# A change to a kernel

A Trainium2 kernel in Tile for eight cores. Each change is traced through the code before it is run; then its result is given, and at the end why.

## The inputs

From the reference program:

~~~python
D_MODEL = 1024
BATCH = 1
SEQ = 2048
DEPTH = 1
N_MIXERS = 4
MIXER_WIDTH = D_MODEL // 4
D_MIX = N_MIXERS * MIXER_WIDTH
SGU_HEADS = 4
SGU_CHUNK = 128
S5_GROUP = 16
S5_GROUPS = MIXER_WIDTH // S5_GROUP
S5_STATE = 64
S5_DT_MIN = 1e-3
S5_DT_MAX = 1e-1
LRU_HEADS = 4
LRU_CONV = 4
LRU_C = 8.0
FOX_HEADS = 4
FOX_HEAD_DIM = MIXER_WIDTH // FOX_HEADS
ATTN_BLOCK = 128
D_FF = 4 * D_MODEL
RMS_EPS = 1e-6
D_IN_PROJ = 8 * MIXER_WIDTH + FOX_HEADS
kernel_name = "hybrid_parallel_heads_sgu_s5_rglru_fox"
_first_inputs = setup_float32
_narrow_inputs = setup_float32
~~~

The reference program's inputs, by name, type and shape, before any split over the cores:

~~~text
x: bfloat16 [1, 2048, 1024]
norm1_g: bfloat16 [1, 1024]
w_in: bfloat16 [1, 1024, 2052]
sgu_norm_g: bfloat16 [1, 256]
sgu_w: bfloat16 [1, 4, 128, 128]
sgu_b: bfloat16 [1, 4, 128]
s5_lambda_re: bfloat16 [1, 16, 64]
s5_lambda_im: bfloat16 [1, 16, 64]
s5_log_dt: bfloat16 [1, 16]
s5_b_re: bfloat16 [1, 16, 64, 16]
s5_b_im: bfloat16 [1, 16, 64, 16]
s5_c_re: bfloat16 [1, 16, 16, 64]
s5_c_im: bfloat16 [1, 16, 16, 64]
s5_d: bfloat16 [1, 256]
s5_glu_w: bfloat16 [1, 256, 256]
s5_glu_b: bfloat16 [1, 256]
lru_conv_w: bfloat16 [1, 4, 256]
lru_conv_b: bfloat16 [1, 256]
lru_wa: bfloat16 [1, 4, 64, 64]
lru_ba: bfloat16 [1, 4, 64]
lru_wx: bfloat16 [1, 4, 64, 64]
lru_bx: bfloat16 [1, 4, 64]
lru_lambda: bfloat16 [1, 256]
fox_fgate_b: bfloat16 [1, 4]
mix_norm_g: bfloat16 [1, 1024]
w_out: bfloat16 [1, 1024, 1024]
norm2_g: bfloat16 [1, 1024]
w_mlp_in: bfloat16 [1, 1024, 4096]
w_mlp_out: bfloat16 [1, 4096, 1024]
final_g: bfloat16 [1024]
~~~

## The kernel

This version passes the check below. Parts that the changes do not touch are left out, as marked.

~~~python
import numpy as np
import ml_dtypes
import concourse.bass as bass
from concourse import mybir
from concourse.libnrt import PhysicalAddress, get_dma_mask_from_physical, logical_to_physical_core_id
BF = mybir.dt.bfloat16
F32 = mybir.dt.float32
AF = mybir.ActivationFunctionType
ALU = mybir.AluOpType
AX = mybir.AxisListType
EIGHT = ("core_a", "core_b", "hbm")
G8 = [list(range(8))]
EPS = 1e-6
NEG = -1.0e30
TWO_PI = 6.2831850
ONE2 = float(np.uint32(0x3F803F80).view(np.float32))
def input_shard_spec():
    return {
        "x": (None, EIGHT, None),
        "s5_lambda_re": (None, EIGHT, None),
        "s5_lambda_im": (None, EIGHT, None),
        "s5_log_dt": (None, EIGHT),
        "s5_b_re": (None, EIGHT, None, None),
        "s5_b_im": (None, EIGHT, None, None),
        "s5_c_re": (None, EIGHT, None, None),
        "s5_c_im": (None, EIGHT, None, None),
        "s5_d": (None, EIGHT),
    }
# ... lines 29 to 48 left out
    def __init__(self, make, parent=None):
        self.make, self.parent, self.real = make, parent, None
    def get(self):
        if self.real is None:
            self.real = self.make() if self.parent is None else self.make(self.parent.get())
        return self.real
    def __getitem__(self, key):
        return Lazy(lambda t: t[key], self)
    def __getattr__(self, name):
        if name not in ("rearrange", "unsqueeze", "broadcast_to", "bitcast"):
            raise AttributeError(name)
        return lambda *a, **k: Lazy(lambda t: getattr(t, name)(*a, **k), self)
    def root(self):
        return self if self.parent is None else self.parent.root()
def real(x):
    return x.get() if isinstance(x, Lazy) else x
class Pools:
    def __init__(self, pool):
        self.pool = pool
    def tile(self, shape, dt, **kw):
        t = Lazy(lambda: self.pool.tile(shape, dt, **kw))
        t.tag, t.bufs = kw.get("tag"), kw.get("bufs", 1)
        return t
class Step:
    def __init__(self, eng, run, outs, ins, name, func=None):
        self.eng, self.run, self.outs, self.ins, self.name, self.func = eng, run, outs, ins, name, func
        self.result = None
class Steps:
    def __init__(self, warm):
        self.steps, self.warm = [], warm
    def add(self, eng, run, outs=(), ins=(), name="", func=None):
        self.steps.append(Step(eng, run, list(outs), list(ins), name, func))
        return self.steps[-1]
    def issue(self, order):
        before = None
        for i in order if order is not None else range(len(self.steps)):
            if i < 0:
                self.warm(i, i != before)
            else:
                st = self.steps[i]
                st.result = st.run()
            before = i
class Engine:
    def __init__(self, steps, eng, name):
        self._steps, self._eng, self._name = steps, eng, name
    def __getattr__(self, op):
        def call(*a, **k):
            def run():
                return getattr(self._eng, op)(*[real(x) for x in a], **{n: real(x) for n, x in k.items()})
            outs = [x for x in a[:1]] + [k[n] for n in ("accum_out",) if n in k]
            ins_ = [x for x in a[1:]] + [x for n, x in k.items() if n != "accum_out"]
            func = next((str(x) for x in a if isinstance(x, AF)), None)
            return self._steps.add(self._name, run, outs, ins_, op, func)
        return call
ORDER = None
LAST = None
def kernel(tc, ins, outs):
    global LAST
    nc = tc.nc
    V, S, T, P, SY = nc.vector, nc.scalar, nc.tensor, nc.gpsimd, nc.sync
# ... lines 109 to 115 left out
    with es:
# ... lines 117 to 125 left out
        def mm(shape, dt=F32, name="mm"):
            return psM.tile(shape, dt, name=name, tag="mm")
        def sm(shape, dt=F32, name="sm"):
            return psS.tile(shape, dt, name=name, tag="sm")
        def st(shape, dt=F32, name="st"):
            return psA.tile(shape, dt, name=name, tag="st")
        def pt_(shape, dt=F32, name="pt"):
            return psB.tile(shape, dt, name=name, tag="pt")
        def po_(shape, dt=F32, name="po"):
            return psO.tile(shape, dt, name=name, tag="po")
        man = es.enter_context(tc.manual_schedule(engines={mybir.EngineType.PE, mybir.EngineType.DVE, mybir.EngineType.Activation, mybir.EngineType.SP}))
        chain = []
        def dep(later, earlier):
            tc.add_manual_dep(later.ins, earlier.ins.name,
                              mybir.DependencyInfo(mybir.DependencyClass.Sync, mybir.DependencyReason.DATA),
                              reason="pace")
        def paced(out, in_, depth=3, after=None):
            i = SY.dma_start(out, in_)
            if len(chain) >= depth:
                dep(i, chain[-depth])
            if after is not None:
                dep(i, after)
            chain.append(i)
            return i
        def flat(ap):
            return ap.flatten()
        xt = pers.tile([128, 2, 1024], BF, name="xt")
# ... lines 153 to 155 left out
        ident = pers.tile([128, 128], BF, name="ident")
        S.dma_start(ident[:], ident_d[:])
        grow = sb.tile([8, 128], BF, name="grow")
        S.dma_start(grow[:], flat(ins["norm1_g"][:]).rearrange("(r f) -> r f", f=128))
        lre = sb.tile([128, 1], BF, name="lre")
        lim = sb.tile([128, 1], BF, name="lim")
        ldt = sb.tile([128, 1], BF, name="ldt")
        grid = sb.tile([128, 145], F32, name="grid")
        w_in = ins["w_in"][0].rearrange("(k p) n -> p k n", p=128)
        win = winp.tile([128, 8, 2052], BF, name="win")
# ... lines 166 to 173 left out
        bfb = sb.tile([128, 4], BF, name="bfb")
        lamc = sb.tile([128, 2], BF, name="lamc")
        braw = sb.tile([128, 2, 16], BF, name="braw")
        craw = sb.tile([32, 2, 2, 64], BF, name="craw")
        drow = sb.tile([32, 1], BF, name="drow")
        oneh = pers.tile([128, 24], F32, name="oneh")
# ... lines 180 to 196 left out
        NV = 36
        vrow = sb.tile([NV, 128], BF, name="vrow")
# ... lines 199 to 204 left out
        masks = sb.tile([128, 512], BF, name="masks")
        SY.dma_start(masks[:], masks_d[bass.ds(pid, 1), :, :].rearrange("o p f -> (o p) f"))
        wg = sb.tile([128, 2, 2, 128], BF, name="wg")
# ... lines 208 to 212 left out
        sgw = sb.tile([128, 4, 128], BF, name="sgw")
        SY.dma_start(sgw[:], ins["sgu_w"][0].rearrange("h t s -> t h s"))
        sgg = sb.tile([128, 256], BF, name="sgg")
        SY.dma_start(sgg[:], ins["sgu_norm_g"][0:1, :].broadcast_to([128, 256]))
        glw = sb.tile([128, 2, 256], BF, name="glw")
        SY.dma_start(glw[:], ins["s5_glu_w"][0].rearrange("(k p) n -> p k n", p=128))
        glb = sb.tile([1, 256], BF, name="glb")
        SY.dma_start(glb[:], ins["s5_glu_b"][0:1, :])
        onec = pers.tile([128, 1], F32, name="onec")
        V.memset(onec[:], 1.0)
        mhalf = pers.tile([128, 2], F32, name="mhalf")
        V.memset(mhalf[:], -0.5)
        onesb = pers.tile([128, 128], BF, name="onesb")
        V.memset(onesb[:], 1.0)
        triu = sb.tile([128, 128], BF, name="triu")
        P.affine_select(triu[:], onesb[:], [[1, 128]], ALU.is_ge, 0.0, base=0, channel_multiplier=-1)
        kaug = sb.tile([98, 8, 256], BF, name="kaug")
        qaug = sb.tile([98, 8, 128], BF, name="qaug")
        vaug = sb.tile([128, 8, 2, 80], BF, name="vaug")
        ust = sb.tile([128, 2052], BF, name="ust")
        mx = sb.tile([128, 8, 4], F32, name="mx")
        s5s = sb.tile([128, 2, 130], BF, name="s5s")
        P.memset(vaug[:, :, :, 64:65], 1.0)
        gt = sb.tile([128, 16, 32], BF, name="gt")
        ca = sb.tile([128, 2, 17, 32], BF, name="ca")
        wst = sb.tile([128, 2, 16, 32], BF, name="wst")
        bbb = sb.tile([128, 2, 32], BF, name="bbb")
# ... lines 240 to 245 left out
        def warm(kind, new):
            if new:
                wps[kind] = (po_, sm, mm, st, pt_)[-1 - kind]([128, 256], F32, "wps")
            w = real(wps[kind])
            T0.matmul(w[:], lhsT=onesb[:], rhs=onesb[:].unsqueeze(1).broadcast_to([128, 2, 128]), start=True, stop=True)
        steps = Steps(warm)
        LAST = steps
        T0, V0, S0, P0, sb0 = T, V, S, P, sb
        T, V, S, P = (Engine(steps, e, n) for e, n in ((T, "PE"), (V, "DVE"), (S, "ACT"), (P, "POOL")))
        sb = Pools(sb0)
        def lazy_ps(f, tag, bufs):
            def tile(shape, dt=F32, name=tag):
                t = Lazy(lambda: f(shape, dt, name))
                t.tag, t.bufs = "ps_" + tag, bufs
                return t
            return tile
        ps0 = (mm, sm, st, pt_, po_)
        mm, sm, st, pt_, po_ = (lazy_ps(f, n, c) for f, n, c in ((mm, "mm", 2), (sm, "sm", 1), (st, "st", 2), (pt_, "pt", 2), (po_, "po", 1)))
        def exchange(stream, outs_, sends):
            def run():
                o = [real(x) for x in outs_]
                with tc.collective(replica_groups=G8, shared_outs=o, sems=1, stream=stream) as cc:
                    inc = 0
                    for dst, src, kw in sends:
                        inc += cc.remote_dma_broadcast_einops(real(dst), real(src), remote_sem=cc.sems[0], **kw)
                    cc.wait_inc(cc.sems[0], inc, acquire=o)
            return steps.add("CC", run, list(outs_), [x for _, x, _ in sends], stream)
        junk = pers.tile([128, 1024], BF, name="junk")
        junk2 = sb.tile([128, 256], BF, name="junk2")
        hx = sb.tile([128, 2, 1024], BF, name="hx", tag="hx")
        def rstd(ssn, n, name):
            r = sb.tile([128, n], F32, name=name + "_r")
            V.tensor_scalar(r[:], ssn, EPS, None, ALU.add)
            P.tensor_tensor(r[:], r[:], mhalf[:, 0:n], ALU.pow)
            return r
        def f32copy(src, shape, name):
            t = sb.tile(shape, F32, name=name)
            V.tensor_copy(t[:], src)
            return t
        ss1 = sb.tile([128, 2], F32, name="ss1")
# ... lines 286 to 289 left out
        def clear(tile):
            def run():
                i = P0.memset(tile[:], 0.0)
                tc.add_manual_dep(i.ins, r1p.result.ins.name,
                                  mybir.DependencyInfo(mybir.DependencyClass.NoSync, mybir.DependencyReason.DATA), reason="after norm1")
                return i
            steps.add("POOL", run, [tile[:]], [r1[1][:]], "memset")
# ... lines 297 to 299 left out
        dtt = sb.tile([128, 1], F32, name="dtt")
# ... lines 301 to 303 left out
        g1 = sb.tile([128, 8], F32, name="g1")
        V.tensor_copy(g1[:], pg1[:])
        thp = sb.tile([128, 1], F32, name="thp")
        V.tensor_scalar(thp[:], limf[:], dtt[:], 1.0 / (2.0 * np.pi), ALU.mult, ALU.mult)
        tph = sb.tile([128, 2, 145], F32, name="tph")
# ... lines 309 to 311 left out
        rnd = sb.tile([128, 2, 145], F32, name="rnd")
        MAGIC = 12582912.0
# ... lines 314 to 317 left out
        sc = sb.tile([128, 2, 145], F32, name="sc")
        S.activation(sc[:], tph[:], AF.Sin, scale=TWO_PI)
        hT = sb.tile([128, 8, 256], BF, name="hT")
# ... lines 321 to 334 left out
        xdt = sb.tile([128, 1], F32, name="xdt")
        V.tensor_tensor(xdt[:], lref[:], dtt[:], ALU.mult)
        magt = sb.tile([128, 17], F32, name="magt")
        S.activation(magt[:], grid[:, 0:17], AF.Exp, scale=xdt[:])
        den = sb.tile([128, 1], F32, name="den")
# ... lines 340 to 344 left out
        fyl = sb.tile([128, 10], F32, name="fyl")
        V.tensor_copy(fyl[:, 8:10], lamc[:])
        fy = fyl[:, 0:8].rearrange("p (b h) -> p b h", b=2)
        src_k = sb.tile([64, 2, 4, 256], BF, name="src_k")
        src_q = sb.tile([64, 2, 4, 128], BF, name="src_q")
        src_v = sb.tile([128, 2, 4, 2, 64], BF, name="src_v")
        def proj(lo):
            pk = mm([128, 256], name="pk")
            for k in range(8):
                T.matmul(pk[:], lhsT=win[:, k, lo:lo + 128], rhs=hT[:, k, :], start=k == 0, stop=k == 7)
            return pk
        def do_k(t):
            pk = proj(1536 + 128 * t)
            for hh in range(2):
                half = pk[64 * hh:64 * hh + 64, :]
                if t == 0:
                    S.copy(src_k[:, :, hh, :], half.unsqueeze(1).broadcast_to([64, 2, 256]))
                else:
                    V.tensor_copy(src_k[:, 0, 2 + hh, :], half)
            if t == 1:
                V.tensor_copy(src_k[:, 1, 2:4, :], src_k[:, 0, 2:4, :])
        def do_v(b):
            pvv = mm([128, 260], name="pvv")
            for k in range(8):
                T.matmul(pvv[:], lhsT=hT[:, k, 128 * b:128 * b + 128], rhs=win[:, k, 1792:2052], start=k == 0, stop=k == 7)
            V.tensor_tensor(fy[:, b, :], pvv[:, 256:260], bfb[:], ALU.add)
            pv4 = pvv[:, 0:256].rearrange("p (h c) -> p h c", h=4)
            V.tensor_copy(src_v[:, 0, :, b, :], pv4)
            return pv4
        def do_q(t):
            pq = proj(1280 + 128 * t)
            for hh in range(2):
                src = pq[64 * hh:64 * hh + 64, :].rearrange("p (b f) -> p b f", b=2)
                if t == 1:
                    V.tensor_scalar(src_q[:, :, 2 * t + hh, :], src, 0.125, None, ALU.mult)
                else:
                    S.mul(src_q[:, :, 2 * t + hh, :], src, 0.125)
        pvA = do_v(0)
        pvB = do_v(1)
        fa = sb.tile([128, 10], F32, name="fa")
        V.scalar_tensor_tensor(fa[:], fyl[:], -1.0, fyl[:], ALU.mult, ALU.max)
        fm = sb.tile([128, 10], F32, name="fm")
        V.tensor_scalar(fm[:], fyl[:], -1.0, 0.0, ALU.mult, ALU.max)
        fe = sb.tile([128, 10], F32, name="fe")
        S.activation(fe[:], fa[:], AF.Exp, scale=-1.0)
        fl = sb.tile([128, 10], F32, name="fl")
# ... lines 391 to 395 left out
        ar = sb.tile([128, 17], F32, name="ar")
        ai = sb.tile([128, 17], F32, name="ai")
# ... lines 398 to 400 left out
        fspl = sb.tile([128, 10], F32, name="fspl")
        V.tensor_tensor(fspl[:], fm[:], fl[:], ALU.add)
        fp3 = sb.tile([128, 3, 8], BF, name="fp3")
        frem = sb.tile([128, 2, 8], F32, name="frem")
# ... lines 405 to 417 left out
        fcum = sb.tile([128, 16], F32, name="fcum")
        ftot = sb.tile([128, 4], F32, name="ftot")
# ... lines 420 to 422 left out
        fall = sb.tile([128, 8, 4], F32, name="fall")
# ... lines 424 to 426 left out
        nre = sb.tile([128, 1], F32, name="nre")
        V.tensor_scalar(nre[:], ar[:, 1:2], -1.0, None, ALU.add)
        fac = sb.tile([128, 4], F32, name="fac")
# ... lines 430 to 434 left out
        bb = sb.tile([128, 2, 16], F32, name="bb")
        btmp = sb.tile([128, 2, 16], F32, name="btmp")
# ... lines 437 to 440 left out
        def halves():
            for g in range(2):
                yield slice(64 * g, 64 * g + 64), slice(16 * g, 16 * g + 16)
        def cmul(dst, base, n, negate_im, E, tname):
            t = [sb.tile([128, 17, 16], F32, name="cm%d" % j, tag=tname[j]) for j in range(4)]
# ... lines 446 to 453 left out
            for pp, cs in halves():
# ... lines 455 to 457 left out
                else:
                    E.tensor_tensor(dst[pp, 1, 0:n, cs], t[2][pp, 0:n, :], t[3][pp, 0:n, :], ALU.add)
        cmul(wst, bb, 16, False, P, ("tau", "ix", "la", "ti"))
        cz = sb.tile([128, 2, 16], F32, name="cz")
        for pp, cs in halves():
# ... lines 463 to 465 left out
        fmask = sb.tile([128, 8, 4], F32, name="fmask")
        foff = sb.tile([128, 4], F32, name="foff")
        V.tensor_tensor(fmask[:], fall[:], oneh[:, 8:16].unsqueeze(2).broadcast_to([128, 8, 4]), ALU.mult)
        V.tensor_reduce(foff[:], fmask[:].rearrange("p r h -> p h r"), AX.X, ALU.add)
        ncc = sb.tile([128, 2, 4], F32, name="ncc")
        V.tensor_tensor(ncc[:], fcum[:, 0:8].rearrange("p (b h) -> p b h", b=2), foff[:].unsqueeze(1).broadcast_to([128, 2, 4]), ALU.add)
        c3 = sb.tile([128, 2, 2, 4, 3], BF, name="c3")
        rem1 = sb.tile([128, 2, 4], F32, name="rem1")
        rem2 = sb.tile([128, 2, 4], F32, name="rem2")
        def dup(t):
            return t[:].unsqueeze(2).broadcast_to([128, 2, 2, 4])
# ... lines 477 to 484 left out
        cx = sb.tile([128, 2, 260], BF, name="cx")
        hsrc = sb.tile([128, 2, 4], BF, name="hsrc")
# ... lines 487 to 490 left out
        hall = sb.tile([128, 8, 2, 4], BF, name="hall")
# ... lines 492 to 494 left out
        src_c = sb.tile([24, 256], BF, name="src_c")
        V.tensor_copy(src_c[:], pc3[:].rearrange("p b f -> p (b f)"))
        exchange("qkv", [kaug[:], qaug[:], vaug[:]], [
            (kaug[0:64], src_k[:].rearrange("p a h f -> p (a h) f"), dict(rearrange="R p S f -> S p R f")),
            (vaug[:, :, :, 0:64], src_v[:].rearrange("p a h b c -> p (a h) b c"), dict(rearrange="R p S b c -> S p R b c")),
            (qaug[0:64], src_q[:].rearrange("p a h f -> p (a h) f"), dict(rearrange="R p S f -> S p R f")),
            (kaug[64:67], src_c[:], dict(rearrange="R (S j) f -> S j R f", sizes={"j": 3})),
        ])
        exchange("halo", [hall[:]], [
            (hall[:], hsrc[:], dict(repeat="R p t f -> S p R t f")),
        ])
        src_u = sb.tile([32, 8, 256], BF, name="src_u")
        for t in range(2):
            pu = proj(512 + 128 * t)
            for s_ in range(4):
                if t == 1:
                    V.tensor_copy(src_u[:, 4 * t + s_, :], pu[32 * s_:32 * s_ + 32, :])
                else:
                    S.copy(src_u[:, 4 * t + s_, :], pu[32 * s_:32 * s_ + 32, :])
        exchange("u", [ust[:]], [(ust[32 * q:32 * q + 32, q:q + 2048], src_u[:], dict(rearrange="R a S f -> S a (R f)")) for q in range(4)])
        pv = po_([128, NV], BF, name="pv")
        T.transpose(pv[:], vrow[:], ident[0:NV, 0:NV])
        vt = pers.tile([128, NV], F32, name="vt")
        V.tensor_copy(vt[:], pv[:])
        wT = sb.tile([128, 2, 4, 128], BF, name="wT")
        for c in range(2):
            pw = (sm if c == 0 else po_)([128, 4, 128], BF, name="pw")
            for m in range(4):
                T.transpose(pw[:, m, :], wst[:, c, 12 - 4 * m:16 - 4 * m, :].rearrange("p a b -> p (a b)"), ident[:])
            S.copy(wT[:, c], pw[:])
        drf = f32copy(drow[:], [32, 1], "drf")
        ddiag = sb.tile([32, 32], BF, name="ddiag")
        V.tensor_scalar(ddiag[:], ident[0:32, 0:32], drf[:], None, ALU.mult)
        pg = sm([32, 16, 32], name="pg")
        T.matmul(pg[:], lhsT=bbb[:, 0, :], rhs=ca[:, 0, 0:16, :], start=True, stop=False)
        T.matmul(pg[:], lhsT=bbb[:, 1, :], rhs=ca[:, 1, 0:16, :], start=False, stop=False)
        T.matmul(pg[:, 0, :], lhsT=ident[0:32, 0:32], rhs=ddiag[:], start=False, stop=True)
        gtm = sb.tile([32, 16, 32], BF, name="gtm")
        S.copy(gtm[:], pg[:])
        for q in range(4):
            V.tensor_copy(gt[32 * q:32 * q + 32, 3 - q:16, :], gtm[:, 0:13 + q, :])
        rho = sb.tile([128, 128], F32, name="rho")
        V.tensor_copy(rho[:], magt[:, 16:17].broadcast_to([128, 128]))
        sp2 = sb.tile([128, 4], F32, name="sp2")
        V.tensor_scalar(sp2[:, 0:2], fspl[:, 8:10], 2.0, None, ALU.mult)
        V.tensor_scalar(sp2[:, 2:4], fspl[:, 8:10], -4.0, None, ALU.mult)
        hb = sb.tile([128, 4], F32, name="hb")
        V.tensor_scalar(hb[:], vt[:, BA:BA + 4], 0.5, None, ALU.mult)
        cdiag = sb.tile([128, 4, 2, 128], BF, name="cdiag")
        for k in range(4):
            for t in range(2):
                P.tensor_scalar(cdiag[:, k, t, :], ident[:], vt[:, CW + 2 * k + t:CW + 1 + 2 * k + t], 0.0, ALU.mult, ALU.add)
        kf = kaug[:].rearrange("p r f -> p (r f)")
        src_o = sb.tile([128, 8, 64], BF, name="src_o")
        gate = []
        def s_chunk(i, c0):
            tot = (2 * i + 2) * 128
            cw = min(512, tot - c0)
            ps = st([128, 512], name="ps")
            last = c0 + cw == tot
            T.matmul(ps[:, 0:cw], lhsT=qaug[0:67, i, :], rhs=kf[0:67, c0:c0 + cw], start=True, stop=not last)
            if last:
                T.matmul(ps[:, cw - 256:cw], lhsT=ident[:], rhs=masks[:, 0:256], start=False, stop=True)
            gate.append(V.tensor_reduce(mx[:, i, c0 // 512:c0 // 512 + 1], ps[:, 0:cw], AX.X, ALU.max, negate=True))
        chunks = [(i, c0) for i in range(8) for c0 in range(0, (2 * i + 2) * 128, 512)]
        s_next = iter(chunks)
        def s_steps(n):
            for _ in range(n):
                s_chunk(*next(s_next))
        def attn_shift(i0, n):
            nm = sb.tile([128, n], F32, name="nm%d" % i0)
            V.tensor_reduce(nm[:], mx[:, i0:i0 + n, :], AX.X, ALU.min)
            mh = sb.tile([128, n, 2], BF, name="mh%d" % i0)
            V.tensor_copy(mh[:, :, 0], nm[:])
            V.tensor_tensor(mh[:, :, 1], nm[:], mh[:, :, 0], ALU.subtract)
            return mh
        def attn_shift2(i0, n, mh):
            pm = sm([2, n, 128], BF, name="pm")
            for j in range(n):
                T.transpose(pm[:, j, :], mh[:, j, :], ident[:])
            V.tensor_copy(qaug[96:98, i0:i0 + n, :], pm[:])
        pTs = {}
        def p_st(i, c0):
            nk = 2 * i + 2
            if c0 == 0:
                pTs[i] = sb.tile([128, 16, 128], BF, name="pT", tag="pT", bufs=2)
            cn = min(4, nk - c0)
            ps = pt_([128, 512], name="pst")
            for j in range(c0, c0 + cn):
                last = j >= nk - 2
                o = ps[:, (j - c0) * 128:(j - c0) * 128 + 128]
                T.matmul(o, lhsT=kf[0:98, j * 128:j * 128 + 128], rhs=qaug[0:98, i, :], start=True, stop=not last)
                if last:
                    mc = 256 + 128 * (j - nk + 2)
                    T.matmul(o, lhsT=ident[:], rhs=masks[:, mc:mc + 128], start=False, stop=True)
            S.activation(pTs[i][:, c0:c0 + cn, :], ps[:, 0:cn * 128].rearrange("p (j f) -> p j f", f=128), AF.Exp)
        def p_pv(po, g, i, c0):
            nk = 2 * i + 2
            for j in range(c0, min(c0 + 4, nk)):
                T.matmul(po[:, g, :], lhsT=pTs[i][:, j, :], rhs=vaug[:, j // 2, j % 2, 0:65], start=j == 0, stop=j == nk - 1)
        def attn_p(i0, n):
            po = po_([128, 4, 65], name="po")
            for g in range(n):
                for c0 in range(0, 2 * (i0 + g) + 2, 4):
                    p_st(i0 + g, c0)
                    p_pv(po, g, i0 + g, c0)
            rs = sb.tile([128, n], F32, name="rs%d" % i0)
            V.reciprocal(rs[:], po[:, 0:n, 64])
            V.tensor_tensor(src_o[:, i0:i0 + n, :], po[:, 0:n, 0:64], rs[:].unsqueeze(2).broadcast_to([128, n, 64]), ALU.mult)
        ynT = pers.tile([128, 8, 256], BF, name="ynT")
        gg = sb.tile([128, 2, 256], BF, name="gg")
        ga = sb.tile([128, 2, 512], BF, name="ga")
        def do_gate(t):
            pc = proj(1024 + 128 * t)
            S.activation(gg[:, t, :], pc[:], AF.Gelu_apprx_tanh)
        def do_a(b):
            pa = mm([128, 512], name="pa")
            for k in range(8):
                T.matmul(pa[:], lhsT=hT[:, k, 128 * b:128 * b + 128], rhs=win[:, k, 0:512], start=k == 0, stop=k == 7)
                if k in (3, 7):
                    s_steps(1)
            S.activation(ga[:, b, :], pa[:], AF.Gelu_apprx_tanh)
        do_gate(0)
        do_gate(1)
        s_steps(2)
        hm = sb.tile([128, 8, 8], F32, name="hm")
        ohp = oneh[:, 0:8].unsqueeze(2).broadcast_to([128, 8, 8])
        V.tensor_tensor(hm[:], hall[:].rearrange("p r t f -> p r (t f)"), ohp, ALU.mult)
        hsel = sb.tile([128, 8], F32, name="hsel")
        V.tensor_reduce(hsel[:], hm[:].rearrange("p r f -> p f r"), AX.X, ALU.add)
        V.tensor_copy(cx[:, :, 0:4], hsel[:].rearrange("p (t f) -> p t f", t=2))
        xc = sb.tile([128, 2, 256], BF, name="xc")
        for t in range(2):
            pc = mm([128, 256], name="pcv")
            for k in range(4):
                T.matmul(pc[:], lhsT=cdiag[:, k, t, :], rhs=cx[:, t, 1 + k:257 + k], start=k == 0, stop=k == 3)
            S.activation(xc[:, t, :], pc[:], AF.Identity, bias=vt[:, CB + t:CB + 1 + t])
        tr_ = sb.tile([128, 2, 256], F32, name="tr_", tag="L0")
        trs = sb.tile([128, 2], F32, name="trs")
        ti_ = sb.tile([128, 2, 256], F32, name="ti_", tag="ti")
        tau = sb.tile([128, 2, 256], F32, name="tau", tag="tau")
        la = sb.tile([128, 2, 256], F32, name="la", tag="la")
        lsum = sb.tile([128, 2, 2], F32, name="lsum")
        for t in range(2):
            pg2 = mm([128, 2, 256], name="pg2")
            for j in range(2):
                T.matmul(pg2[:, j, :], lhsT=wg[:, j, t, :], rhs=xc[:, t, :], start=True, stop=True)
            S.activation(tr_[:, t, :], pg2[:, 0, :], AF.Tanh, bias=hb[:, t:t + 1], scale=0.5, accum_out=trs[:, t:t + 1])
            S.activation(ti_[:, t, :], pg2[:, 1, :], AF.Tanh, bias=hb[:, 2 + t:3 + t], scale=0.5)
            S.activation(tau[:, t, :], tr_[:, t, :], AF.Tanh, bias=sp2[:, t:t + 1], scale=sp2[:, t:t + 1])
        s_steps(2)
        vv = sb.tile([128, 2, 128], F32, name="vv", tag="ca3")
        pvs = mm([128, 2, 128], name="pvs")
        for c in range(2):
            for m in range(4):
                T.matmul(pvs[:, c, :], lhsT=wT[:, c, m, :], rhs=ust[:, 4 * m + 3:4 * m + 3 + 16 * 127 + 1:16], start=m == 0, stop=m == 3)
        S.copy(vv[:], pvs[:])
        rt = sb.tile([128, 2, 128], F32, name="rt", tag="ca0")
        t5 = sb.tile([128, 2, 128], F32, name="t5", tag="ca1")
        cosB = cosT.unsqueeze(1).broadcast_to([128, 2, 128])
        sinB = sinT.unsqueeze(1).broadcast_to([128, 2, 128])
        V.tensor_tensor(rt[:], vv[:], cosB, ALU.mult)
        V.tensor_tensor(t5[:], vv[:], sinB, ALU.mult)
        V.tensor_tensor(rt[:, 0, :], rt[:, 0, :], t5[:, 1, :], ALU.add)
        V.tensor_tensor(rt[:, 1, :], rt[:, 1, :], t5[:, 0, :], ALU.subtract)
        rs5 = sb.tile([128, 2, 128], F32, name="rs5", tag="ca2")
        for c in range(2):
            V.tensor_tensor_scan(rs5[:, c, :], rho[:], rt[:, c, :], 0.0, ALU.mult, ALU.add)
        V.tensor_tensor(rt[:], rs5[:], cosB, ALU.mult)
        V.tensor_tensor(t5[:], rs5[:], sinB, ALU.mult)
        V.tensor_tensor(s5s[:, 0, 1:129], rt[:, 0, :], t5[:, 1, :], ALU.subtract)
        V.tensor_tensor(s5s[:, 1, 1:129], rt[:, 1, :], t5[:, 0, :], ALU.add)
        s_steps(2)
        do_a(0)
        mh0 = attn_shift(0, 4)
        pY = sm([128, 16, 32], name="pY")
        for m in range(4):
            l = ust[:, 4 * m + 3:4 * m + 3 + 16 * 127 + 1:16]
            T.matmul(pY[:, 4 * m:16, :], lhsT=l, rhs=gt[:, 0:16 - 4 * m, :], start=m == 0, stop=False)
        for c in range(2):
            T.matmul(pY[:], lhsT=s5s[:, c, 0:128], rhs=ca[:, c, 1:17, :], start=False, stop=c == 1)
        ysrc = sb.tile([128, 512], BF, name="ysrc")
        S.activation(ysrc[:], pY[:].rearrange("p i c -> p (i c)"), AF.Gelu_apprx_tanh)
        yrec = sb.tile([128, 2, 8, 32], BF, name="yrec")
        exchange("yb", [yrec[:]], [(yrec[:, b], ysrc[b::2, :], dict(rearrange="R (S a) (i c) -> S (a i) R c", sizes={"a": 8, "i": 16})) for b in range(2)])
        do_a(1)
        attn_shift2(0, 4, mh0)
        s_steps(2)
        mh4 = attn_shift(4, 2)
        sq = sb.tile([128, 2, 256], F32, name="sq", tag="sq")
        S.activation(sq[:], tau[:], AF.Sqrt, scale=0.25)
        for t in range(2):
            S.activation(la[:, t, :], tr_[:, t, :], AF.Exp, bias=sp2[:, 2 + t:3 + t], scale=sp2[:, 2 + t:3 + t])
        trt = sb.tile([128, 2], F32, name="trt")
        V.scalar_tensor_tensor(trt[:], trs[:], 256.0, sp2[:, 2:4], ALU.add, ALU.mult)
        S.activation(lsum[:, 0, :], trt[:], AF.Exp)
        ix = sb.tile([128, 2, 256], F32, name="ix", tag="ix")
        P.tensor_scalar(ti_[:], ti_[:], 1.0, 1.0, ALU.add, ALU.mult)
        P.tensor_tensor(ix[:], ti_[:], xc[:], ALU.mult)
        attn_shift2(4, 2, mh4)
        s_steps(1)
        lh = sb.tile([128, 2, 256], F32, name="lh", tag="tau")
        lb = ti_
        def lru_b():
            P.tensor_tensor(ix[:], sq[:], ix[:], ALU.mult)
            V.scalar_tensor_tensor(lb[:], la[:], 1.0, ix[:], ALU.add, ALU.mult)
        def lru_scan():
            for t in range(2):
                V.tensor_tensor_scan(lh[:, t, :], la[:, t, :], lb[:, t, :], 0.0, ALU.mult, ALU.add)
                V.tensor_copy(lsum[:, 1, t:t + 1], lh[:, t, 255:256])
        lall = sb.tile([128, 8, 4], F32, name="lall")
        def lru_send():
            exchange("lru", [lall[:]], [
                (lall[:], lsum[:].rearrange("p a b -> p (a b)"), dict(repeat="R p f -> S p R f")),
            ])
        wo = pers.tile([128, 8, 1024], BF, name="wo")
        wm1 = [pers.tile([128, 8, 2048], BF, name="wm1a")]
        w1 = ins["w_mlp_in"][0].rearrange("(k p) n -> p k n", p=128)
        fgb = pers.tile([128, 1024], BF, name="fgb")
        wm1S = ExitStack()
        def load_wm1(half):
            for cg in range(8 * half, 8 * half + 8):
                lo = 256 * (cg % 8)
                for k4 in range(2):
                    paced(wm1[half][:, 4 * k4:4 * k4 + 4, lo:lo + 256], w1[:, 4 * k4:4 * k4 + 4, 256 * cg:256 * cg + 256], depth=2)
        def load_a():
            w_out = ins["w_out"][0].rearrange("(k p) n -> p k n", p=128)
            for k2 in range(4):
                paced(wo[:, 2 * k2:2 * k2 + 2, :], w_out[:, 2 * k2:2 * k2 + 2, :], depth=2, after=gate[0].result if k2 == 0 else None)
            load_wm1(0)
        def load_b():
            winS.close()
            wm1p = wm1S.enter_context(tc.sbuf_pool(name="wm1p", bufs=1, side="right", reuse_waits="tile"))
            wm1.append(wm1p.tile([128, 8, 2048], BF, name="wm1b"))
            load_wm1(1)
            SY.dma_start(fgb[:], ins["final_g"][:].unsqueeze(0).broadcast_to([128, 1024]))
        steps.add("SP", load_a, [wo[:]], [mx[:, 0, 0:1]], "load_a")
        steps.add("SP", load_b, [win[:, :, :]], [wo[:]], "load_b")
        lru_b()
        attn_p(0, 4)
        lru_scan()
        lru_send()
        s_steps(20 - len(gate))
        mh6 = attn_shift(6, 2)
        psg = sm([128, 4, 128], BF, name="psg")
        for h in range(4):
            T.transpose(psg[:, h, :], sgw[:, h, :], ident[:])
        sgT = sb.tile([128, 4, 128], BF, name="sgT")
        S.copy(sgT[:], psg[:])
        P.affine_select(sgT[:], sgT[:], [[0, 4], [1, 128]], ALU.is_ge, 0.0, base=0, channel_multiplier=-1)
        ssv = sb.tile([128, 2], F32, name="ssv")
        for b in range(2):
            S.activation(junk[:, 0:256], ga[:, b, 256:512], AF.Square, scale=1.0 / 16, accum_out=ssv[:, b:b + 1])
        rv = rstd(ssv[:], 2, "nv")
        attn_shift2(6, 2, mh6)
        vn = sb.tile([128, 4, 2, 64], BF, name="vn")
        ya = sb.tile([128, 2, 256], BF, name="ya")
        def sgu_v():
            for b in range(2):
                V.scalar_tensor_tensor(vn[:, :, b, :], ga[:, b, 256:512].rearrange("p (h c) -> p h c", h=4), rv[:, b:b + 1],
                                       sgg[:].rearrange("p (h c) -> p h c", h=4), ALU.mult, ALU.mult)
        def sgu_mix():
            px = mm([128, 4, 2, 64], name="px")
            for h in range(4):
                T.matmul(px[:, h], lhsT=sgT[:, h, :], rhs=vn[:, h, :, :], start=True, stop=True)
            for h in range(4):
                V.scalar_tensor_tensor(ya[:, :, 64 * h:64 * h + 64], px[:, h], vt[:, SGB + h:SGB + 1 + h], ga[:, :, 64 * h:64 * h + 64], ALU.add, ALU.mult)
        gst = {}
        def group_ss(y, name, amp=1.0):
            ss = sb.tile([128, 2], F32, name=name + "_ss")
            for b in range(2):
                S.activation(junk[:, 0:256], y[:, b, :], AF.Square, scale=amp / 16, accum_out=ss[:, b:b + 1])
            gst[name] = rstd(ss[:], 2, name)
        def group_out(y, cblk, name, amp=1.0, perm=False):
            r = gst[name]
            yb = sb.tile([128, 2, 256], BF, name=name + "_yb", tag="g_yb")
            for b in range(2):
                V.tensor_scalar(yb[:, b, :], y[:, b, :], r[:, b:b + 1], amp, ALU.mult, ALU.mult)
            pt = sm([128, 2, 2, 128], BF, name=name + "_pt")
            for b in range(2):
                for t in range(2):
                    T.transpose(pt[:, t, b, :], yb[:, b, 128 * t:128 * t + 128], ident[:])
            for t in range(2):
                g = vt[:, MG + cblk + t:MG + 1 + cblk + t]
                if perm:
                    S.mul(ynT[:, cblk + t, :].rearrange("p (a b i) -> p b a i", b=2, i=16), pt[:, t].rearrange("p b (a i) -> p b a i", i=16), g)
                else:
                    S.mul(ynT[:, cblk + t, :], pt[:, t].rearrange("p b f -> p (b f)"), g)
        lend = sb.tile([128, 2, 8], F32, name="lend")
        lpk = sb.tile([128, 2, 8], F32, name="lpk")
        hin = sb.tile([128, 2], F32, name="hin")
        yc = sb.tile([128, 2, 256], F32, name="yc", tag="L0")
        ycb = sb.tile([128, 2, 256], BF, name="ycb")
        s2 = sb.tile([128, 2, 256], BF, name="s2")
        ssc = sb.tile([128, 2], F32, name="ssc")
        rcb = sb.tile([128, 2, 2], BF, name="rcb")
        def lru_fin():
            for t in range(2):
                V.tensor_tensor_scan(lend[:, t, :], lall[:, :, t], lall[:, :, 2 + t], 0.0, ALU.mult, ALU.add)
            for t in range(2):
                V.scalar_tensor_tensor(lpk[:, t, :], lend[:, t, :], 1.0, oneh[:, 0:8], ALU.mult, ALU.mult, accum_out=hin[:, t:t + 1])
            for t in range(2):
                V.tensor_tensor_scan(yc[:, t, :], la[:, t, :], lb[:, t, :], hin[:, t:t + 1], ALU.mult, ALU.add)
            P.tensor_tensor(ycb[:], yc[:], gg[:], ALU.mult)
            S.activation(s2[:], ycb[:], AF.Square, scale=1.0 / 16)
        def lru_norm():
            pss = sm([128, 2], name="pss")
            for b in range(2):
                for t in range(2):
                    T.matmul(pss[:, b:b + 1], lhsT=s2[:, t, 128 * b:128 * b + 128], rhs=onesb[:, 0:1], start=t == 0, stop=t == 1)
            gst["rc"] = rstd(pss[:], 2, "rc")
        def lru_norm2():
            rc = gst["rc"]
            V.tensor_copy(rcb[:, 0, :], rc[:])
            V.tensor_tensor(rcb[:, 1, :], rc[:], rcb[:, 0, :], ALU.subtract)
            pR = sm([128, 256], name="pR")
            for b in range(2):
                for j in range(2):
                    T.matmul(pR[:, 128 * b:128 * b + 128], lhsT=rcb[:, j, b:b + 1].broadcast_to([128, 128]), rhs=ident[:], start=j == 0, stop=j == 1)
            for t in range(2):
                V.scalar_tensor_tensor(ynT[:, 4 + t, :], ycb[:, t, :], vt[:, MG + 4 + t:MG + 5 + t], pR[:], ALU.mult, ALU.mult)
        yrf = yrec[:].rearrange("p b r c -> p b (r c)")
        ybT = sb.tile([128, 2, 2, 128], BF, name="ybT")
        yg = sb.tile([128, 2, 256], F32, name="yg", tag="tau")
        tg = sb.tile([128, 2, 256], F32, name="tg", tag="ix")
        def glu1():
            pyt = sm([128, 2, 2, 128], BF, name="pyt")
            for b in range(2):
                for t in range(2):
                    T.transpose(pyt[:, b, t, :], yrf[:, b, 128 * t:128 * t + 128], ident[:])
            S.copy(ybT[:], pyt[:])
        def glu2():
            pgl = mm([128, 2, 256], name="pgl")
            for b in range(2):
                for t in range(2):
                    T.matmul(pgl[:, b, :], lhsT=ybT[:, b, t, :], rhs=glw[:, t, :], start=t == 0, stop=False)
                T.matmul(pgl[:, b, :], lhsT=onesb[0:1, :], rhs=glb[:], start=False, stop=True)
            S.activation(tg[:], pgl[:], AF.Tanh, scale=0.5)
        def glu3():
            V.scalar_tensor_tensor(yg[:], tg[:], 1.0, yrf, ALU.add, ALU.mult)
            group_ss(yg, "gb_", 0.5)
        sgu_v()
        sgu_mix()
        group_ss(ya, "ga_")
        attn_p(4, 2)
        lru_fin()
        lru_norm()
        glu1()
        lru_norm2()
        glu2()
        group_out(ya, 0, "ga_")
        glu3()
        attn_p(6, 2)
        yd = sb.tile([128, 2, 256], BF, name="yd")
        exchange("yd", [yd[:]], [
            (yd[:].rearrange("p b (h c) -> p (b h) c", h=4), src_o[:], dict(rearrange="R p S f -> S p R f")),
        ])
        group_out(yg, 2, "gb_", amp=0.5, perm=True)
        x2f = pers.tile([128, 2, 1024], F32, name="x2f")
        x2b = sb.tile([128, 2, 1024], BF, name="x2b", tag="hx")
        h2T = pers.tile([128, 8, 256], BF, name="h2T")
        pws = {}
        for b in range(2):
            for n in range(2):
                pw = (st if b == 0 else pt_)([128, 512], name="pwo")
                cs = slice(512 * n, 512 * n + 512)
                T.matmul(pw[:], lhsT=ident[:], rhs=xt[:, b, cs], start=True, stop=False)
                for k in (0, 1, 4, 5, 2, 3):
                    T.matmul(pw[:], lhsT=ynT[:, k, 128 * b:128 * b + 128], rhs=wo[:, k, cs], start=False, stop=False)
                pws[b, n] = pw
        ssd = sb.tile([128, 2], F32, name="ssd")
        S.activation(junk[:, 0:256], yd[:, 0, :], AF.Square, scale=1.0 / 16, accum_out=ssd[:, 0:1])
        V.scalar_tensor_tensor(junk2[:], yd[:, 1, :], 1.0 / 256, yd[:, 1, :], ALU.mult, ALU.mult, accum_out=ssd[:, 1:2])
        rd = rstd(ssd[:], 2, "rd")
        ydn = sb.tile([128, 2, 256], BF, name="ydn")
        for b in range(2):
            V.tensor_scalar(ydn[:, b, :], yd[:, b, :], rd[:, b:b + 1], None, ALU.mult)
        for b in range(2):
            pdt = (sm if b == 0 else mm)([128, 2, 128], BF, name="pdt")
            for t in range(2):
                T.transpose(pdt[:, t, :], ydn[:, b, 128 * t:128 * t + 128], ident[:])
            for t in range(2):
                g = vt[:, MG + 6 + t:MG + 7 + t]
                if b == 1:
                    V.tensor_scalar(ynT[:, 6 + t, 128 * b:128 * b + 128], pdt[:, t], g, None, ALU.mult)
                else:
                    S.mul(ynT[:, 6 + t, 128 * b:128 * b + 128], pdt[:, t], g)
        for b in range(2):
            for n in range(2):
                pw = pws[b, n]
                cs = slice(512 * n, 512 * n + 512)
                for k in range(6, 8):
                    T.matmul(pw[:], lhsT=ynT[:, k, 128 * b:128 * b + 128], rhs=wo[:, k, cs], start=False, stop=k == 7)
                if n == 0:
                    V.tensor_copy(x2b[:, b, cs], pw[:])
                else:
                    S.copy(x2b[:, b, cs], pw[:])
        for b in range(2):
            for n in range(2):
                pt = (mm if n == 0 else po_)([128, 4, 128], BF, name="pt2")
                for k in range(4):
                    kk = n * 4 + k
                    T.transpose(pt[:, k, :], x2b[:, b, kk * 128:kk * 128 + 128], ident[:])
                if n == 0:
                    g = vt[:, N2:N2 + 4].unsqueeze(2).broadcast_to([128, 4, 128])
                    V.tensor_tensor(h2T[:, 0:4, b * 128:b * 128 + 128], pt[:], g, ALU.mult)
                else:
                    for k in range(4, 8):
                        S.mul(h2T[:, k, b * 128:b * 128 + 128], pt[:, k - 4, :], vt[:, N2 + k:N2 + k + 1])
        for b in range(2):
            for n in range(2):
                V.tensor_copy(x2f[:, b, 512 * n:512 * n + 512], pws[b, n][:])
        phs = []
        for m in range(4):
            ph = (sm, mm, mm, po_)[m]([128, 256], name="ph")
            phs.append(ph)
        for k4 in range(2):
            for m in range(4):
                for k in range(4 * k4, 4 * k4 + 4):
                    T.matmul(phs[m][:], lhsT=wm1[0][:, k, 128 * m:128 * m + 128], rhs=h2T[:, k, :], start=k == 0, stop=k == 7)
        steps.issue(ORDER)
        T, V, S, P = T0, V0, S0, P0
        mm, sm, st, pt_, po_ = ps0
        mixs.close()
        late = es.enter_context(tc.sbuf_pool(name="late", bufs=1, reuse_waits="tile"))
        w2 = ins["w_mlp_out"][0].rearrange("(k p) n -> p k n", p=128)
        w2t = []
        for m in range(32):
            wt = late.tile([128, 1024], BF, name="wt%d" % m)
            w2t.append(wt)
        sb = late
        ss2 = sb.tile([128, 2], F32, name="ss2")
        rsq = sb.tile([128, 2], F32, name="rsq")
        hid = sb.tile([128, 32, 256], BF, name="hid")
        for m in range(32):
            paced(w2t[m][:], w2[:, m, :])
        for m in range(32):
            ph = real(phs[m]) if m < 4 else mm([128, 256], name="ph")
            for k in range(8 if m >= 4 else 0):
                T.matmul(ph[:], lhsT=wm1[m // 16][:, k, 128 * (m % 16):128 * (m % 16) + 128], rhs=h2T[:, k, :], start=k == 0, stop=k == 7)
            rl = sb.tile([128, 256], BF, name="rl", bufs=6)
            S.activation(rl[:], ph[:], AF.Relu)
            V.tensor_tensor(hid[:, m, :], rl[:], rl[:], ALU.mult)
            if m in (8, 10):
                b = (m - 8) // 2
                S.activation(junk[:], x2f[:, b, :], AF.Square, scale=1.0 / 32, accum_out=ss2[:, b:b + 1])
            if m == 12:
                V.tensor_scalar(rsq[:], ss2[:], EPS, None, ALU.add)
                V.reciprocal(rsq[:], rsq[:])
        wm1S.close()
        gatp = es.enter_context(tc.sbuf_pool(name="gatp", bufs=1, side="right", reuse_waits="tile"))
        gats = [gatp.tile([128, 7, 1024], BF, name="gat%d" % b) for b in range(2)]
        out_v = outs[0][0].rearrange("(r b p) d -> b p r d", p=128, b=2)
        def send_to_first(cc, b, cols, sems):
            for arm in tc.SwitchCoreId([mybir.EngineType.Pool, mybir.EngineType.SP]):
                rank = arm.logical % 8
                phys = [logical_to_physical_core_id(arm.logical - rank + r, arm.node_id_4, trn_type="TRN2") for r in range(8)]
                ways = [get_dma_mask_from_physical(p, phys[0]) for p in phys]
                first = PhysicalAddress.from_phys(phys[0], node_id=arm.node_id_4)
                if rank > 0:
                    for (lo, hi), sem in zip(cols, sems):
                        cc.remote_dma(gats[b][:, rank - 1, lo:hi], osbs[b][:, lo:hi], remote_sem=sem,
                                      pid=first.pnc, routing_id=first.rid, dma_engine_mask=ways[rank])
                else:
                    if b == 0:
                        cc.wait_entry_barrier(synchronizes=[gats[0][:]])
                    SY.dma_start(out_v[b][:, 0, :], osbs[b][:])
                    for (lo, hi), sem in zip(cols, sems):
                        cc.wait_inc(sem, sum(bin(w).count("1") for w in ways[1:]), acquire=[gats[b][:, :, lo:hi]])
                        SY.dma_start(out_v[b][:, 1:8, lo:hi], gats[b][:, :, lo:hi])
        osbs = [sb.tile([128, 1024], BF, name="osb%d" % b) for b in range(2)]
        parts = [[(0, 512), (512, 1024)], [(0, 512), (512, 768), (768, 1024)]]
        with tc.collective(replica_groups=G8, shared_outs=[g[:] for g in gats], sems=5, stream="out") as cc:
            for b in range(2):
                x3g = sb.tile([128, 1024], BF, name="x3g", tag="x3g")
                ss3 = sb.tile([128, 3], F32, name="ss3%d" % b)
                r3 = sb.tile([128, 1], F32, name="r3%d" % b)
                last = len(parts[b]) - 1
                for n, (lo, hi) in enumerate(parts[b]):
                    cs = slice(lo, hi)
                    pm0 = st([128, 512], name="pm0")
                    for m in range(32):
                        T.matmul(pm0[:, 0:hi - lo], lhsT=hid[:, m, 128 * b:128 * b + 128], rhs=w2t[m][:, cs], start=m == 0, stop=m == 31)
                    x3 = sb.tile([128, 512], F32, name="x3", tag="x3", bufs=2)
                    V.scalar_tensor_tensor(x3[:, 0:hi - lo], pm0[:, 0:hi - lo], rsq[:, b:b + 1], x2f[:, b, cs], ALU.mult, ALU.add)
                    S.activation(junk[:, 0:hi - lo], x3[:, 0:hi - lo], AF.Square, scale=1.0 / 32, accum_out=ss3[:, n:n + 1])
                    if n == 0:
                        V.tensor_scalar(ss3[:, 0:1], ss3[:, 0:1], EPS, None, ALU.add)
                    elif n < last:
                        V.tensor_tensor(ss3[:, 0:1], ss3[:, 0:1], ss3[:, n:n + 1], ALU.add)
                    V.tensor_tensor(x3g[:, cs], x3[:, 0:hi - lo], fgb[:, cs], ALU.mult)
                P.tensor_tensor(r3[:], ss3[:, 0:1], ss3[:, last:last + 1], ALU.add)
                P.tensor_tensor(r3[:], r3[:], mhalf[:, 0:1], ALU.pow)
                cols = [(0, 1024)] if b == 0 else [(c, c + 256) for c in range(0, 1024, 256)]
                for lo, hi in cols:
                    V.tensor_scalar(osbs[b][:, lo:hi], x3g[:, lo:hi], r3[:], None, ALU.mult)
                send_to_first(cc, b, cols, cc.sems[0:1] if b == 0 else cc.sems[1:5])
~~~

## The check

Each version is built for the chip and then run in the instruction-level simulator with its race detector on. The run must end, and the outputs must be finite and agree with the reference within bounds. A version can fail by a data race, a semaphore race, a deadlock, NaN or inf, wrong values, a read of memory that it has not written, or a refusal by the build. The simulator fills memory that was never written with NaN and refuses most reads of bytes that still belong to an earlier tile. Tile gives a tile its slot at its first write; tiles of one tag take their slots in the order in which the code first writes them, while other ready work may be reordered; a deadlock over slots is found when the kernel is built. The race detector takes semaphore waits and drains, with what follows from them, as order. Queue order serves between TensorE's matmuls and transposes, except in the row-tile case below; on another engine it does not order a compute instruction's write after an earlier compute instruction's read, whatever the distance. It also counts as data races, when nothing orders them, two engines on one PSUM bank and 32-partition quadrant, reads included; two matmuls from different row tiles of one tiling mode into one bank and quadrant; and two Pool instructions in which different Q7 cores both read or both write the same 16 partitions, the cores being counted from each operand's start partition. A wait on an engine's compute instruction covers its earlier compute instructions. Most reads of SBUF or PSUM bytes last written under another tensor's name are refused, padding included.

## Change 1, to the kernel above

~~~diff
--- before.py
+++ after.py
@@ -697,7 +697,7 @@
         lb = ti_
         def lru_b():
             P.tensor_tensor(ix[:], sq[:], ix[:], ALU.mult)
-            V.scalar_tensor_tensor(lb[:], la[:], 1.0, ix[:], ALU.add, ALU.mult)
+            P.scalar_tensor_tensor(lb[:], la[:], 1.0, ix[:], ALU.add, ALU.mult)
         def lru_scan():
             for t in range(2):
                 V.tensor_tensor_scan(lh[:, t, :], la[:, t, :], lb[:, t, :], 0.0, ALU.mult, ALU.add)
@@ -751,7 +751,7 @@
         ya = sb.tile([128, 2, 256], BF, name="ya")
         def sgu_v():
             for b in range(2):
-                V.scalar_tensor_tensor(vn[:, :, b, :], ga[:, b, 256:512].rearrange("p (h c) -> p h c", h=4), rv[:, b:b + 1],
+                P.scalar_tensor_tensor(vn[:, :, b, :], ga[:, b, 256:512].rearrange("p (h c) -> p h c", h=4), rv[:, b:b + 1],
                                        sgg[:].rearrange("p (h c) -> p h c", h=4), ALU.mult, ALU.mult)
         def sgu_mix():
             px = mm([128, 4, 2, 64], name="px")
@@ -831,7 +831,7 @@
                 T.matmul(pgl[:, b, :], lhsT=onesb[0:1, :], rhs=glb[:], start=False, stop=True)
             S.activation(tg[:], pgl[:], AF.Tanh, scale=0.5)
         def glu3():
-            V.scalar_tensor_tensor(yg[:], tg[:], 1.0, yrf, ALU.add, ALU.mult)
+            P.scalar_tensor_tensor(yg[:], tg[:], 1.0, yrf, ALU.add, ALU.mult)
             group_ss(yg, "gb_", 0.5)
         sgu_v()
         sgu_mix()
@@ -859,7 +859,7 @@
                 pw = (st if b == 0 else pt_)([128, 512], name="pwo")
                 cs = slice(512 * n, 512 * n + 512)
                 T.matmul(pw[:], lhsT=ident[:], rhs=xt[:, b, cs], start=True, stop=False)
-                for k in (0, 1, 4, 5, 2, 3):
+                for k in range(6):
                     T.matmul(pw[:], lhsT=ynT[:, k, 128 * b:128 * b + 128], rhs=wo[:, k, cs], start=False, stop=False)
                 pws[b, n] = pw
         ssd = sb.tile([128, 2], F32, name="ssd")
~~~

### Trace

1. Hunks in order.
 - `lru_b`: `lb = (la + 1.0) * ix` moves from VectorE to Pool. It touches `lb` (that is `ti_`, tag "ti"), `la`, and `ix` (tag "ix"), all [128,2,256] fp32.
 - `sgu_v`: two multiplies move to Pool. They touch `vn`, `ga`, `rv` and `sgg`.
 - `glu3`: `yg = (tg + 1) * yrf` moves to Pool. It touches `yg` (tag "tau"), `tg` (tag "ix") and `yrec`.
 - Output projection: the order `(0,1,4,5,2,3)` becomes `range(6)`. It touches `ynT`, `wo` and four PSUM tiles `pw`.
 No tile, tag, semaphore or shape is added.

2. Memory of the new Pool operands. Pool cannot reach PSUM, as the Trainium skill's PSUM page states. `la`, `ix`, `ti_`, `vn`, `ga`, `sgg`, `tg`, `yg` and `yrec` come from `sb.tile` or its alias, and `rv` is made in `rstd` by `sb.tile`. PSUM inputs such as `pvs`, `px` and `pR` stay on other engines: `sgu_mix` and `lru_norm2` still say `V.scalar_tensor_tensor`. The memory rule is therefore met.

3. Is the operation itself accepted on Pool? The printed kernel gives Pool `tensor_scalar` with an immediate pair and with a pointer scalar (`vt[:, CW + ...]` for `cdiag`), and `tensor_tensor` with mixed fp32 and bf16 (`P.tensor_tensor(ix[:], ti_[:], xc[:], ALU.mult)`). No `P.scalar_tensor_tensor` is printed before the change. `(ti+1)*xc` is written as two Pool instructions where one would do, which is a mild sign against it. The Trainium skill does not say whether Pool takes the three-operand form. This remains the open risk, and no printed line shows a refusal.

4. `lru_b`, hand run. Pool writes `ix = (ti+1)*xc`, then `ix = sq*ix`, then `lb = (la+1)*ix`. The last writes over `ti_`, whose only remaining reader is the first product. All operands start at partition 0 and cover 128 partitions, so Q7 core k serves 16k..16k+15 in each; the GPSIMD page's hazard needs a different core's partitions, and none is touched. `lb` is next read by `V.tensor_tensor_scan(lh...)` and again in `lru_fin`. Both follow in issue order, and Tile puts a semaphore on the Pool-to-VectorE edge.

5. `sgu_v`, trips b = 0 and 1. The output `vn[:, :, b, :]` is [128,4,64], and both inputs are viewed as `p (h c)` with h=4, c=64: [128,4,64]. `rv[:, b:b+1]` is [128,1] fp32, written by `rstd`'s Pool power. The two trips write disjoint bytes. `T.matmul(px[:, h], lhsT=sgT[:, h, :], rhs=vn[:, h, :, :])` reads after both, across engines with a tracked edge. `P.affine_select(sgT...)` is earlier on Pool and independent.

6. `glu3` and its tags. `tg` takes the "ix" slot, so it needs the last reader of `ix`: that reader is now Pool's `lb` instruction. The `tg` write by `S.activation(tg[:], pgl[:], AF.Tanh...)` comes after `lru_b` in issue order, so the release is waited for. `yg` takes the "tau" slot after `lh`, whose readers are `V.tensor_copy(lsum[:, 1, t:t + 1], ...)`. Could Pool wait in a cycle? Pool's `yg` write waits for VectorE's copy and ScalarE's `tg`; neither depends on `yg`. `group_ss(yg)` reads after it. No cycle forms.

7. Is Pool free to reorder? `manual_schedule` names PE, DVE, Activation and SP, not Pool. Ready Pool work may move, but its data edges remain: `yc` to `ycb`, `ss` to `rstd`. Same-tag first writes stay in code order. The cmul lines are partly left out, but their Pool uses of "tau", "ix", "la" and "ti" are much earlier than every changed line.

8. The k order. With `ORDER = None`, `issue` walks steps in program order. `ynT` blocks 0,1 come from `group_out(ya, 0, ...)`, 4,5 from `lru_norm2`, 2,3 from `group_out(yg, 2, ...)`; all precede the `pw` loop. Both orders cover {0,1,2,3,4,5} once, and 6,7 with `stop=k == 7` follow. The start is still `lhsT=ident[:]` with `start=True`, in the bank each `pw` owns alone. Only fp32 summation order changes.

9. Would a step list with fixed indices shift? Step counts are equal: one Pool step replaces one VectorE step, and six matmuls remain six per tile.

10. Weighing. Races, slots, values and accumulation all close. The riskiest new access is Pool's write of `lb` over `ti_` before VectorE's scan; it closes by `lb = ti_` being issued ahead of `lru_scan()` with a tracked edge. The remaining danger is a build refusal of the three-operand form on Pool, which nothing printed establishes. A pass is forecast, with that refusal as the chief alternative.

Verdict before the run: it passes the check (chance of passing: 54 in 100).

### Result

The version was refused by the build.

~~~text
ValueError: I-830: Engine Pool is invalid for TensorScalarPtr instruction. Must be DVE. A scalar_tensor_tensor runs only on the Vector engine (DVE), and the compiler refuses the program. Use nc.vector.scalar_tensor_tensor
~~~

## Trying a fix

I-830 says that `scalar_tensor_tensor`, built as `TensorScalarPtr`, must run on DVE, and that Pool is invalid for it. The message names no kernel line. Three lines of change 1 issue that form on Pool: `lb` in `lru_b`, `vn` in `sgu_v` (once for each `b`) and `yg` in `glu3`. In issue order `lru_b` comes first, and each of the other two would be refused in turn. Step 3 left this question open. The new order `range(6)` plays no part. A repair can keep the three results on Pool with forms that the passing kernel already gives it: `tensor_scalar`, then `tensor_tensor`. `la` is read again by the scans, so its sum goes into `lb`; `tg` has no later reader. An fp32 tile in the spent `sq` slot keeps the product for `vn` unrounded.

~~~diff
--- before.py
+++ after.py
@@ -698,5 +698,6 @@
         def lru_b():
             P.tensor_tensor(ix[:], sq[:], ix[:], ALU.mult)
-            P.scalar_tensor_tensor(lb[:], la[:], 1.0, ix[:], ALU.add, ALU.mult)
+            P.tensor_scalar(lb[:], la[:], 1.0, 1.0, ALU.add, ALU.mult)
+            P.tensor_tensor(lb[:], lb[:], ix[:], ALU.mult)
         def lru_scan():
             for t in range(2):
@@ -750,8 +751,10 @@
         vn = sb.tile([128, 4, 2, 64], BF, name="vn")
         ya = sb.tile([128, 2, 256], BF, name="ya")
+        vf = sb.tile([128, 2, 256], F32, name="vf", tag="sq")
         def sgu_v():
             for b in range(2):
-                P.scalar_tensor_tensor(vn[:, :, b, :], ga[:, b, 256:512].rearrange("p (h c) -> p h c", h=4), rv[:, b:b + 1],
-                                       sgg[:].rearrange("p (h c) -> p h c", h=4), ALU.mult, ALU.mult)
+                P.tensor_scalar(vf[:, b, :], ga[:, b, 256:512], rv[:, b:b + 1], 0.0, ALU.mult, ALU.add)
+                P.tensor_tensor(vn[:, :, b, :], vf[:, b, :].rearrange("p (h c) -> p h c", h=4),
+                                sgg[:].rearrange("p (h c) -> p h c", h=4), ALU.mult)
         def sgu_mix():
             px = mm([128, 4, 2, 64], name="px")
@@ -832,5 +835,6 @@
             S.activation(tg[:], pgl[:], AF.Tanh, scale=0.5)
         def glu3():
-            P.scalar_tensor_tensor(yg[:], tg[:], 1.0, yrf, ALU.add, ALU.mult)
+            P.tensor_scalar(tg[:], tg[:], 1.0, 1.0, ALU.add, ALU.mult)
+            P.tensor_tensor(yg[:], tg[:], yrf, ALU.mult)
             group_ss(yg, "gb_", 0.5)
         sgu_v()
~~~

No three-operand form is left on Pool, and both replacement forms already build there. All operands start at partition 0, so each Q7 core keeps its own partitions. `vf` has the shape and dtype of `sq` and waits for `sq`'s Pool reader, which is issued earlier, so no space is added. Four more steps shift nothing, because `ORDER` is `None`. The remaining risks are a slot wait on the freely scheduled Pool queue and a fault that the refusal hid; both look small. Chance of passing: 86 in 100.

The patched version passed the check.

The run confirms that nothing refused is left on Pool and that `vf` in the `sq` slot builds and runs clean; no run tested a single hunk alone, and the patched version was not run on a chip. The patch cures the fault and keeps the three results on Pool and the order `range(6)`. It gives up the single instruction per product: four more steps, and scratch writes to `vf` and over `tg`.

## Why change 1 failed

The rule that decides the case comes from the message: the build accepts a `scalar_tensor_tensor` on the Vector engine alone. Engine and operation together are refused, whatever the operands' memory, partitions or order. Before the change these three calls were issued on `V`, as the printed `scalar_tensor_tensor` calls of the passing kernel are, and that is what protected them.

On a chip. The build refuses this version, so no program exists and nothing reaches a chip.

The trace in hindsight. Step 3 went wrong. It asked the right question, found that "No `P.scalar_tensor_tensor` is printed before the change", and then left it as an open risk because "no printed line shows a refusal". Step 10 turned that into a forecast of a pass, so the absence of a rule was in effect read as permission.

The printed code pointed the other way. `P.tensor_scalar(ti_[:], ti_[:], 1.0, 1.0, ALU.add, ALU.mult)` followed by `P.tensor_tensor(ix[:], ti_[:], xc[:], ALU.mult)` computes the pattern `(a + 1) * b` that one `scalar_tensor_tensor` expresses on `V` in `glu3`. Step 3 called this "a mild sign against it"; it deserved more weight, although it is evidence and not proof. Its words "where one would do" were wrong for Pool. The patched version spells `lb` and `yg` in that same two-instruction form, and it passed.

Step 6 places the last reader of `ix` correctly, but its slot argument, like the order and summation checks in steps 4 to 9, could not matter once the build refused the operation.

To carry over. When a change moves an instruction to another engine, check that this engine takes that very operation, apart from operand memory and ordering; a `scalar_tensor_tensor` builds on the Vector engine alone. A passing kernel that spells the same arithmetic as two Pool instructions is a warning to weigh heavily.
